# A change to a kernel

A Trainium2 kernel in Tile. Each change is traced through the code before it is run; then its result is given, and at the end why.

## The inputs

From the reference program:

~~~python
D_MODEL = 2048
BATCH = 1
SEQ = 512
DEPTH = 1
CHUNK = 64
LEFT_CHUNKS = 8
BAND = LEFT_CHUNKS + 1
MIX_WIDTH = D_MODEL
ATTN_WIDTH = MIX_WIDTH // 2
POOL_WIDTH = MIX_WIDTH - ATTN_WIDTH
HEAD_DIM = 128
N_HEADS = ATTN_WIDTH // HEAD_DIM
REL_CLIP = 128
POOL_WINDOWS = (2, 4, 8, 16)
N_POOL_GROUPS = len(POOL_WINDOWS)
POOL_GROUP = POOL_WIDTH // N_POOL_GROUPS
IN_WIDTH = 3 * ATTN_WIDTH + POOL_WIDTH
D_FF = 5632
CONV_WIDTH = 3
NORM_EPS = 1e-6
kernel_name = "hybrid_chunked_attn_multiscale_pool_convffn"
_drawn_inputs = setup_inputs
def setup_inputs(seed: int = 0) -> dict:
    key = jax.random.key(seed)
    ks = jax.random.split(key, 16)
    f32 = jnp.float32
    nrm = lambda k, shape, s: jax.random.normal(k, shape, f32) * s
    gain = lambda k, n: 1.0 + 0.02 * jax.random.normal(k, (DEPTH, n), f32)
    return {
        "x": nrm(ks[0], (BATCH, SEQ, D_MODEL), 1.0),
        "pre_mix_g": gain(ks[1], D_MODEL),
        "w_in": nrm(ks[2], (DEPTH, D_MODEL, IN_WIDTH), D_MODEL ** -0.5),
        "rel_bias": nrm(ks[3], (DEPTH, N_HEADS, 2 * REL_CLIP + 1), 0.1),
        "pool_w": nrm(ks[4], (DEPTH, N_POOL_GROUPS, POOL_GROUP, POOL_GROUP), POOL_GROUP ** -0.5),
        "pool_scale": gain(ks[5], POOL_WIDTH),
        "w_o": nrm(ks[6], (DEPTH, MIX_WIDTH, D_MODEL), MIX_WIDTH ** -0.5),
        "post_mix_g": gain(ks[7], D_MODEL),
        "pre_ffn_g": gain(ks[8], D_MODEL),
        "w_up": nrm(ks[9], (DEPTH, D_MODEL, 2 * D_FF), D_MODEL ** -0.5),
        "conv_w": nrm(ks[10], (DEPTH, CONV_WIDTH, 2 * D_FF), CONV_WIDTH ** -0.5),
        "conv_b": nrm(ks[11], (DEPTH, 2 * D_FF), 0.01),
        "w_down": nrm(ks[12], (DEPTH, D_FF, D_MODEL), D_FF ** -0.5),
        "post_ffn_g": gain(ks[13], D_MODEL),
    }
def setup_inputs(seed=0):
    import zlib
    import numpy as np
    out = dict(_drawn_inputs(seed))
    spreads = {}
    factors = {'pre_mix_g': 3.249,
     'rel_bias': 5.425,
     'pool_scale': 3.342,
     'post_mix_g': 3.428,
     'pre_ffn_g': 3.434,
     'conv_b': 6.831,
     'post_ffn_g': 4.813}
    for name, (base, spread) in spreads.items():
        noise = np.random.default_rng([zlib.crc32(name.encode()), seed]).standard_normal(out[name].shape)
        drawn = base * np.exp(spread * noise) if base else spread * noise
        out[name] = __import__('jax').numpy.asarray(drawn.astype(out[name].dtype))
    for name, factor in factors.items():
        out[name] = (out[name] * factor).astype(out[name].dtype)
    return out
~~~

## The kernel

This version passes the check below. Parts that the changes do not touch are left out, as marked.

~~~python
import math
from contextlib import ExitStack
import concourse.bass as bass
import concourse.tile as tile
from concourse import mybir
from concourse._compat import with_exitstack
from concourse.masks import make_identity
F32 = mybir.dt.float32
F32R = mybir.dt.float32r
AF = mybir.ActivationFunctionType
ALU = mybir.AluOpType
AX = mybir.AxisListType
P = 128
S = 512
D = 2048
NT = S // P
KD = D // P
CHUNK = 64
HEADS = 8
DH = 128
ATTN = HEADS * DH
WINDOWS = (2, 4, 8, 16)
F = 5632
KF = F // P
EPS = 1e-6
WARM = 9
NU = KF // 2
EARLY = 5
PAIRED = EARLY - 1
CU = 4
AHEAD = 3
T = S // 2
SCALE = 1.0 / math.sqrt(DH)
PAD = 16
V_PREMIX = 0
V_POSTMIX = V_PREMIX + KD
V_PREFFN = V_POSTMIX + KD
V_PSCALE = V_PREFFN + KD
V_CONV = V_PSCALE + 8
V_ALL = V_CONV + 4 * 2 * KF
def f32(ap):
    return ap.bitcast(F32)
def rows(w, r0, c0, a, b):
    return w[r0:r0 + a * P, c0:c0 + b].rearrange("(a p) c -> p a c", p=P)
class Weights:
    def __init__(self, specs, load, ahead):
        self.specs, self.load, self.ahead, self.tiles, self.used = specs, load, ahead, [], 0
    def prefetch(self, n=None):
        upto = min(len(self.specs), self.used + (self.ahead if n is None else n))
        while len(self.tiles) < upto:
            self.tiles.append(self.load(*self.specs[len(self.tiles)]))
    def get(self, name, ahead=None):
        assert self.specs[self.used][0] == name, (self.specs[self.used][0], name)
        self.used += 1
        self.prefetch(0)
        self.prefetch(ahead)
        tile_, self.tiles[self.used - 1] = self.tiles[self.used - 1], None
        return tile_
@with_exitstack
def encoder_layer(ctx: ExitStack, tc: tile.TileContext, x, xT, vecs, rel, post_mix, post_ffn,
# ... lines 61 to 63 left out
    const = ctx.enter_context(tc.tile_pool(name="const", bufs=1))
    phase = ctx.enter_context(ExitStack())
    big = phase.enter_context(tc.tile_pool(name="big", bufs=1))
    mixing = ctx.enter_context(ExitStack())
    acc = mixing.enter_context(tc.tile_pool(name="acc", bufs=1))
    psum = ctx.enter_context(tc.tile_pool(name="psum", bufs=1, space=bass.MemoryType.PSUM))
    singles = ctx.enter_context(ExitStack())
    def upper(name, stack):
        return stack.enter_context(tc.tile_pool(name=name, bufs=1, space=bass.MemoryType.PSUM, reuse_waits="tile"))
    upper_pool = upper("psb", singles)
    dram = ctx.enter_context(tc.tile_pool(name="dram", bufs=1, space=bass.MemoryType.DRAM))
    cycle = list(range(8))
    def bank(name, at=None):
        if at is None:
            at = cycle.pop(0)
            cycle.append(at)
        pool = psum if at < 2 else upper_pool
        return pool.tile([P, 512], F32, tag=f"ps{at}", bufs=1, name=name)
    def acc8(name, which, dt=F32):
        return acc.tile([P, 2048], dt, tag="acc" + which, bufs=2, name=name)
    def raw4(name):
        return big.tile([P, 1024], F32, tag="raw", bufs=6, name=name)
    def w4(name):
        return big.tile([P, 1024], F32R, tag="w4", bufs=8, name=name)
    vec = const.tile([P, V_ALL], F32, name="vec")
    nc.sync.dma_start(vec[:, :V_CONV], vecs[:, :V_CONV])
    ident = const.tile([P, P], F32, name="ident")
    make_identity(nc, ident)
    ones = const.tile([P, 1], F32, name="ones")
    nc.vector.memset(ones, 1.0)
    early = const.tile([P, P], F32, name="early")
    nc.vector.memset(early, 0.0)
    table = const.tile([P, 1], F32, name="table")
    nc.scalar.activation(table, ones, AF.Copy)
    mhalf = const.tile([P, NT], F32, name="mhalf")
    nc.vector.memset(mhalf, -0.5)
    idle = bank("idle")
    for _ in range(WARM):
        nc.tensor.matmul(idle[:, :P], early, early, start=True, stop=True)
    def col(v, i):
        return vec[:, v + i:v + i + 1]
    def split(hi, lo, src, scale=None):
        if scale is None:
            rounded = nc.scalar.activation(hi, src, AF.Copy)
            nc.vector.tensor_sub(lo, src, f32(hi))
        else:
            rounded = nc.scalar.activation(hi, src, AF.Copy, scale=scale)
            nc.vector.scalar_tensor_tensor(lo, src, scale, f32(hi), op0=ALU.mult, op1=ALU.subtract)
        split.last = rounded.ins
        return rounded.ins
    def load_w(name, src, a, b, ring=w4):
        n = a * b
        raw, hi, lo = raw4(name + "r"), ring(name + "h"), ring(name + "l")
        load_w.last = nc.sync.dma_start(raw[:, :n].rearrange("p (a b) -> p a b", a=a), src).ins
        split(hi[:, :n], lo[:, :n], raw[:, :n])
        return tuple(v[:, :n].rearrange("p (a b) -> p a b", a=a) for v in (hi, lo))
    def mm3(ps, l, r, first, last):
        nc.tensor.matmul(ps, l[0], r[0], start=first, stop=False)
        nc.tensor.matmul(ps, l[0], r[1], start=False, stop=False)
        nc.tensor.matmul(ps, l[1], r[0], start=False, stop=last)
    def whole(name):
        return big.tile([P, 8 * S], F32R, tag="hT", bufs=4, name=name)
    def hT4(name, shape):
        return whole(name).rearrange("p (s a b) -> p s a b", s=2, a=shape)
    def factor8(v, a):
        return v.rearrange("p (a s b) -> p s a b", s=2, a=a)
    def blk(hT, kb, sl=slice(None)):
        return tuple(hT[kb // 4][:, part, kb % 4, sl] for part in range(2))
    def part(w, *idx):
        return tuple(v[(slice(None),) + idx] for v in w)
    def token_sums(ps, squares):
        for t in range(NT):
            nc.tensor.matmul(ps[:, t:t + 1], squares[:, t * P:(t + 1) * P], ones, start=True, stop=True)
    def rstd(r, ssq):
        nc.vector.tensor_scalar(r, ssq, 1.0 / D, EPS, op0=ALU.mult, op1=ALU.add)
        wo_sums.mark = nc.gpsimd.tensor_tensor(r, r, mhalf[:, :r.shape[-1]], op=ALU.pow).ins
    def spread(ps, r):
        for t in range(NT):
            nc.tensor.transpose(ps[:, t * P:(t + 1) * P], r[:, t:t + 1].to_broadcast([P, P]), ident)
    def halves(name, w, c0, a, b):
        n = KD // a
        return [(f"{name}_{i}", rows(w, i * a * P, c0, a, b), a, b) for i in range(n)]
    def head_cols(what, h):
        return {"q": 0, "k": ATTN, "u": 3 * ATTN}[what] + h * P
    def qk_specs(h):
        return halves(f"q{h}", w_in, head_cols("q", h), 8, P), halves(f"k{h}", w_in, head_cols("k", h), 8, P)
    def v_specs(i):
        return halves(f"v{i}", w_in, 2 * ATTN + i * 512, 2, 512)
    def pm_spec(g):
        return [(f"pm{g}", pool_w[g].rearrange("(a p) c -> p a c", p=P), 2, 256)]
# ... lines 154 to 164 left out
    def wo_quarter(m, kh):
        return w_o[kh * ATTN:(kh + 1) * ATTN, m * ATTN:(m + 1) * ATTN]
    wo_sum = {i: dram.tile([ATTN, ATTN], F32, name=f"wo_sum{i}") for i in (5, 7, 6, 3)}
    wo_factor = {1: wo_quarter(0, 0), 2: wo_quarter(0, 1), 4: wo_quarter(1, 1), **wo_sum}
    WO_ORDER = 1, 2, 6, 7, 4, 5, 3
# ... lines 170 to 173 left out
    def wo_sums():
        def piece(src, r):
            return src[r * 256:(r + 1) * 256, :]
        steps = [(5, wo_quarter(1, 1), 0), (7, wo_quarter(0, 0), 0), (5, wo_quarter(1, 0), 1), (7, wo_quarter(1, 0), 1),
                 (6, wo_sum[5], 0), (6, wo_quarter(0, 0), 1), (3, wo_sum[6], 0), (3, wo_quarter(0, 1), 1)]
        for n, src, add in steps:
            for r in range(4):
                if add:
                    with tc.issue_after(wo_sums.mark):
                        nc.gpsimd.dma_start(piece(wo_sum[n], r), piece(src, r), accum_op=ALU.add)
                else:
                    with tc.issue_after(load_w.last):
                        nc.sync.dma_start(piece(wo_sum[n], r), piece(src, r))
                yield
    summing = wo_sums()
    weights = Weights(specs, load_w, 4)
    R = const.tile([P, S], F32, name="R")
    rt = const.tile([P, NT], F32, name="rt")
    const.tile([P, 40], F32, name="place")
    xt = [acc8(f"xT{i}", "AABB"[i]).rearrange("p (a b) -> p a b", a=4) for i in range(4)]
    hT = [hT4(f"hT{i}", 4) for i in range(4)]
    first = {}
    for s in [s for pair in zip(*qk_specs(0)) for s in pair]:
        first[s[0]] = raw4(s[0] + "r"), w4(s[0] + "h"), w4(s[0] + "l")
    ps0 = {what: bank(what + "0") for what in "qk"}
    chunks = {0: 1, 1: 3, 4: 4, 8: 4, 12: 4}
# ... lines 200 to 219 left out
    def mix(kb):
        return mixT[kb // 4][:, kb % 4, :]
    with tc.tile_pool(name="p1", bufs=2, reuse_waits="tile") as p1:
        def t512(tag, dt=F32, bufs=2):
            return p1.tile([P, S], dt, tag=tag, bufs=bufs, name=tag)
# ... lines 225 to 234 left out
        recip = p1.tile([P, len(WINDOWS), PAD], F32, name="recip", bufs=1)
# ... lines 236 to 239 left out
        pth = p1.tile([P, 1408], F32R, tag="pth", bufs=1, name="pth")
        ptl = p1.tile([P, 1408], F32R, tag="ptl", bufs=1, name="ptl")
        PT_AT, PT_Q = (0, 512, 896, 1152), (0, P, 2 * P, 2 * P)
# ... lines 243 to 247 left out
        def keep(what, h, ps):
            f = t512("tmp")
            nc.vector.tensor_mul(f, ps, R)
            hi, lo = t512(what + "h", F32R), t512(what + "l", F32R)
            split(hi, lo, f)
            state[what, h] = hi, lo
        def project(name, between=None):
            ps = bank(name)
            next(summing, None)
            for i in range(2):
                if i and between:
                    between()
                w = weights.get(f"{name}_{i}")
                for j in range(8):
                    kb = 8 * i + j
                    mm3(ps, part(w, j), blk(hT, kb), kb == 0, kb == KD - 1)
            return ps
        def head(what, h):
            keep(what, h, project(f"{what}{h}"))
# ... lines 267 to 279 left out
        def v_keep(i, ps):
            vh, vl = (acc8(f"v{p}{i}", "B", F32R).rearrange("p (a b) -> p a b", a=NT) for p in "hl")
            for t in range(NT):
                split(vh[:, t, :], vl[:, t, :], ps[t], rt[:, t:t + 1])
            state["v"] = vh, vl
        def load_bias(h):
            state["bias", h] = t512("bias", bufs=1)
            nc.sync.dma_start(state["bias", h], rel[h])
        def scores(h):
# ... lines 289 to 295 left out
            for t in range(NT):
# ... lines 297 to 301 left out
                nm = p1.tile([P, 1], F32, tag="st", bufs=16, name="nm")
                nc.vector.tensor_reduce(nm, s[:, :n], axis=AX.X, op=ALU.max, negate=True)
                sm = p1.tile([P, 1], F32, tag="st", bufs=16, name="sm")
                nc.scalar.activation(s[:, :n], s[:, :n], AF.Exp, bias=nm, accum_out=sm)
                rs = p1.tile([P, 1], F32, tag="st", bufs=16, name="rs")
# ... lines 307 to 311 left out
        def turn(h):
            probs = [state.pop(("p", h, t)) for t in range(NT)]
            pts = [bank(f"pt{h}_{k}") for k in range(3)]
            pts = [pts[0], pts[1][:, P:], pts[2][:, 2 * P:], pts[1][:, :P]]
            for k in (0, 1, 3, 2):
                for t in range(k, NT):
                    nc.tensor.transpose(pts[k][:, (t - k) * P:(t - k + 1) * P],
                                        probs[t][:, k * P:(k + 1) * P], ident)
            for k in range(NT):
                n, at = S - k * P, PT_AT[k] + k * P - PT_Q[k]
                split(pth[:, at:at + n], ptl[:, at:at + n], pts[k])
        def values(h):
            ps = bank(f"a{h}")
            d = slice((h % 4) * DH, (h % 4 + 1) * DH)
            for k in range(NT):
                sl = slice(PT_AT[k], PT_AT[k] + S - PT_Q[k])
                mm3(ps[:, PT_Q[k]:], part(state["v"], k, d), (pth[:, sl], ptl[:, sl]), k == 0, k == NT - 1)
            nc.scalar.activation(mix(h), ps, AF.Copy)
        def pool_proj(g, j):
            pool_keep(g, j, project(f"u{2 * g + j}"))
        def pool_keep(g, j, ps):
            w = WINDOWS[g]
            u = p1.tile([P, PAD + S], F32, tag="u", bufs=2, name="u")
# ... lines 335 to 337 left out
            while step < w:
                nxt = p1.tile([P, PAD + S], F32, tag="us", bufs=2, name="us")
# ... lines 340 to 343 left out
            edge = p1.tile([P, PAD], F32, tag="uf", bufs=2, name="uf")
# ... lines 345 to 353 left out
        def pool_mix(g, keep_):
            w = weights.get(f"pm{g}")
            d = [state.pop(("pool", g, a)) for a in range(2)]
            for j in range(2):
                ps = bank(f"pm{g}_{j}", 4 + j if g == 3 else None)
                for a in range(2):
                    mm3(ps, part(w, a, slice(j * P, (j + 1) * P)), d[a], a == 0, a == 1)
                keep_(HEADS + 2 * g + j, ps, col(V_PSCALE, 2 * g + j))
        def keep_mix(kb, ps, scale):
            nc.scalar.activation(mix(kb), ps, AF.Copy, scale=scale)
# ... lines 364 to 367 left out
        def spread1():
            spread(psr, rt)
            nc.vector.tensor_copy(R, psr)
        load_bias(0)
        q1 = project("q1", spread1)
# ... lines 373 to 397 left out
        def quarter(k, t, k0, n):
            kb = 8 * k + k0
            return mixT[kb // 4][:, kb % 4:kb % 4 + n, t * T:(t + 1) * T]
        first_h = [t512("s", F32R, bufs=4) for _ in range(4)]
        first_l = [z[:, a * S:(a + 1) * S] for z in (pth, ptl) for a in range(2)]
        def first_factor(kb, tb):
            at = kb % 2 * T + tb * P
            return tuple(v[kb // 2][:, at:at + P] for v in (first_h, first_l))
# ... lines 406 to 408 left out
        def difference(k0, n):
            b11, b12 = quarter(0, 0, k0, n), quarter(0, 1, k0, n)
            nc.vector.tensor_sub(b11, b11, b12)
        GROUPS = (0, 4), (4, 2), (6, 2)
# ... lines 413 to 421 left out
        for _ in summing:
            pass
        def eight(name, v=None):
            v = factor8(whole(name) if v is None else v, 8)
            return [v[:, :, :4, :], v[:, :, 4:, :]]
        wo_f = {i: eight(f"mf{i}") for i in (2, 6, 5, 3)}
        def put(f, k0, n, v):
            hi, lo = (f[k0 // 4][:, half, k0 % 4:k0 % 4 + n, :] for half in range(2))
            split(hi, lo, v)
        def mf(i, k0, n, v):
            put(wo_f[i], k0, n, v)
        def at(f, kb, sl=slice(None)):
            return tuple(f[kb // 4][:, half, kb % 4, sl] for half in range(2))
        def second(k0, n):
            mf(2, k0, n, quarter(1, 0, k0, n))
        def others(k0, n):
            b11, b12, b21, b22 = (quarter(k, t, k0, n) for k, t in ((0, 0), (0, 1), (1, 0), (1, 1)))
            mf(3, k0, n, b22)
            nc.vector.tensor_sub(b12, b22, b12)
            nc.vector.scalar_tensor_tensor(b22, b11, -1.0, b22, op0=ALU.mult, op1=ALU.subtract)
            mf(6, k0, n, b22)
            mf(5, k0, n, b11)
            nc.vector.scalar_tensor_tensor(b21, b22, -1.0, b21, op0=ALU.mult, op1=ALU.subtract)
# ... lines 445 to 458 left out
        def wo_product(i, cc, ps, between=None):
            for q in range(4):
                w = weights.get(f"wo{i}{cc}_{q}")
                if i == 3:
                    factors.prefetch(4 - len(weights.specs) + weights.used)
                for j in range(2):
                    kb = 2 * q + j
                    for t in range(2):
                        l = first_factor(kb, t) if i == 1 else at(wo_f[i], kb, slice(t * P, (t + 1) * P))
                        mm3(ps[t], l, part(w, j), kb == 0, kb == 7)
                if between:
                    between(q)
        def new_banks(name, at):
            return {(cc, t): bank(f"{name}{cc}{t}", at + 2 * cc + t) for cc in range(2) for t in range(2)}
        X = new_banks("mx", 0)
# ... lines 474 to 481 left out
    NC = (NU - 2) // CU
    H, C = S // 2, D // 2
    gd = [[dram.tile([P, CU, 2, H], F32, name=f"gd{c}_{i}") for i in range(2)] for c in range(NC)]
    gd_last = [dram.tile([P, 2, S], F32, name=f"gd{u}") for u in (NU - 2, NU - 1)]
    sums = {n: dram.tile([2 * P, C], F32, name=f"sum{n}") for n in ("11", "16", "53", "74", "57")}
    ctx.enter_context(tc.tile_pool(name="edge", bufs=1, side="right")).tile([P, 56], F32, name="edge")
    pr = ctx.enter_context(tc.tile_pool(name="pr", bufs=2, side="right", reuse_waits="tile"))
    ps_ = phase.enter_context(tc.tile_pool(name="side", bufs=1, side="right", reuse_waits="tile"))
    later, turns = {}, {}
    def side(name):
        return ps_.tile([P, S], F32, tag="side", bufs=1, name=name)
    def right_tile(tag, name, dt=F32R):
        n = turns[tag] = turns.get(tag, -1) + 1
        if later and n % (2 + LATER[tag]) >= 2:
            return later[tag](name, dt)
        return pr.tile([P, CU, S], dt, tag=tag, bufs=2, name=name)
    LATER = {"raw1": 1, "wh": 2, "wl": 1}
    def raw1(name, dt=F32):
        return right_tile("raw1", name, dt)
    def in_turn(dest, src):
        with tc.issue_after(in_turn.last):
            in_turn.last = nc.sync.dma_start(dest, src).ins
        return in_turn.last
    in_turn.last = load_w.last
    def w_block(j, l, c=0, cs=slice(0, C)):
        r = 256 * CU * c
        return w_down[r:r + 256 * CU, l * C + cs.start:l * C + cs.stop].rearrange(
            "(u j p) n -> p u j n", j=2, p=P)[:, :, j, :]
    wd_sum = {i: dram.tile([P, CU, C], F32, name=f"wd_sum{i}") for i in (5, 7, 6, 4)}
    def wd_sums():
        for n, src, add in ((5, w_block(0, 0), 0), (7, w_block(0, 1), 0), (5, w_block(0, 1), 1), (7, w_block(1, 1), 1),
                            (6, wd_sum[5], 0), (6, w_block(1, 1), 1), (4, wd_sum[6], 0), (4, w_block(1, 0), 1)):
            for u in range(CU):
                if add:
                    with tc.issue_after(factors.last_add):
                        nc.gpsimd.dma_start(wd_sum[n][:, u, :], src[:, u, :], accum_op=ALU.add)
                else:
                    with tc.issue_after(factors.last_load):
                        nc.sync.dma_start(wd_sum[n][:, u, :], src[:, u, :])
                yield
    def right(c, cc):
        cs = slice(cc * S, (cc + 1) * S)
        def load(j, l, ring=None):
            b = (ring or (later["raw2"] if j else raw1))(f"b{j}{l}")
            (nc.sync.dma_start if c else in_turn)(b, w_block(j, l, c, cs))
            return b
        def first_chunk(i):
            if i in (1, 2):
                return ahead.pop((cc, i), None) or load(i - 1, 0, later[f"raw{i}"] if cc else raw1)
            b = (raw1 if i in (7, 3) else later["raw2"])(f"b{i}")
            in_turn(b, w_block(1, 1, c, cs) if i == 3 else wd_sum[i][:, :, cs])
            return b
# ... lines 534 to 551 left out
            hi, lo = right_tile("wh", "bh"), right_tile("wl", "bl")
            split(hi, lo, v)
            order = yield hi, lo
    ORDER, LAST_ORDER = (1, 5, 7, 6, 2, 3, 4), (1, 2, 5, 7, 6, 3, 4)
    def order_of(c, cc):
        return LAST_ORDER if (c, cc) == (NC - 1, 1) else ORDER
    ORDER0 = ((0, 1), (0, 2), (1, 1), (1, 2), *((cc, i) for cc in range(2) for i in (5, 7, 6, 3, 4)))
    DEST = {1: "16", 5: "57", 7: "57", 6: "16", 2: "11", 3: "53", 4: "74"}
    ADDED = {2: 1, 3: 5, 4: 7}
    kept, begun, ahead = {}, set(), {}
    def multiply(l, r):
        ps = [bank(f"p{t}") for t in range(2)]
        for u in range(CU):
            for t in range(2):
                mm3(ps[t], part(l, u, slice(t * P, (t + 1) * P)), part(r, u), u == 0, u == CU - 1)
        return ps
# ... lines 568 to 586 left out
    x2d = [dram.tile([P, D], F32, name=f"x2d{t}") for t in range(2, NT)]
    def hold(tag, name, dt=F32R):
        return pr.tile([P, CU, S], dt, tag=tag, bufs=2, name=name)
    def hold_factor(tag, name):
        return [factor8(hold(tag, f"{name}{i}").rearrange("p a b -> p (a b)"), 4) for i in range(2)]
    def hold_rows(tag, name):
        return [hold(tag, f"{name}{i}", F32).rearrange("p a b -> p (a b)") for i in range(2)]
    class Factors:
        AHEAD, LOOK = 4, 6
        def __init__(self):
# ... lines 597 to 610 left out
            self.last = n - 1
            self.alone = *range(EARLY), n - 1
            self.raw, self.made, self.loaded, self.used = {}, [], 0, 0
            self.held = {"x": [], "r": []}
            self.homes = []
        def block(self, k, m, kh):
            return w_up[k // 2, k % 2, m, kh]
        def source(self, k, i):
            if i == 1:
                return "y"
            if i == 2:
                return "z"
            if i == 7:
                return "v" if k < EARLY else "y"
            if i in (6, 3) and k in (2, 3):
                return "v"
            return "w" if i == 4 and k in self.alone else "x"
        LOADS = {"x": (1, 1), "w": (1, 1), "y": (0, 0), "z": (0, 1), "v": (1, 0), "u": (0, 1)}
        def ahead(self, k, v):
            self.raw[k, "x"] = v
            nc.sync.dma_start(v, self.block(k, 1, 1))
            self.add(k, "x", 1, 0)
        def load(self, k, i):
# ... lines 634 to 637 left out
            held, n = (self.held["x"], 3) if in_x else (self.held["r"], 6)
            if len(held) >= n and held[-n] in self.raw:
                return False
            if in_x and p3 is None:
# ... lines 642 to 651 left out
        def add(self, k, what, m, kh):
            self.last_add = nc.gpsimd.dma_start(self.raw[k, what], self.block(k, m, kh), accum_op=ALU.add).ins
        def make(self, k, i):
            early, what = k < EARLY, self.source(k, i)
            v = self.raw[k, what]
            if i == 6 and k in (2, 3):
                nc.vector.tensor_add(v, v, self.raw.pop((k, "w")))
            if i == 3 and k:
                nc.vector.tensor_add(v, v, self.raw.pop((k, "u" if early else "z")))
            hi, lo = self.homes.pop(0) if self.homes else (w4("wfh"), w4("wfl"))
            split(hi, lo, v)
            if i == 4 and k not in self.alone:
                self.add(k, "x", 1, 0)
# ... lines 665 to 672 left out
            self.made.append(tuple(v.rearrange("p (a b) -> p a b", a=8) for v in (hi, lo)))
        def prefetch(self, n):
            upto = self.used + n + max(0, 2 - self.used)
            while n > 0 and len(self.made) < min(len(self.order), upto):
                self.look(upto + self.LOOK)
                self.make(*self.order[len(self.made)])
            if n > 0:
                self.look(upto + self.LOOK)
        def begin(self, homes):
            self.homes = homes
            while self.homes:
                self.look(len(self.made) + 1)
                self.make(*self.order[len(self.made)])
        def look(self, upto):
            while self.loaded < min(len(self.order), upto) and self.load(*self.order[self.loaded]):
                self.loaded += 1
        def get(self, n=AHEAD):
            self.used += 1
            self.prefetch(0)
            self.prefetch(n)
            v, self.made[self.used - 1] = self.made[self.used - 1], None
            return v
    def flat(v):
        return v.rearrange("p a b -> p (a b)")
    p3, factors = None, Factors()
    banks, gates, zs, t57, pairs = {}, {}, {}, {}, None
    def raw_x(name):
        return p3.tile([P, 1024], F32, tag="x", bufs=3, name=name)
    HOMES = {(0, "12"): 4, (1, "12"): 5, (2, "12"): 6, (3, "12"): 7, (4, "12"): 3,
             (0, "57"): 0, (1, "57"): 1, (2, "57"): 0, (3, "57"): 2,
             (0, "6"): 2, (1, "6"): 4, (2, "6"): 4,
             (0, "34"): 2, (1, "34"): 0, (2, "34"): 5, (3, "34"): 1}
    def half_bank(k, i):
        tag = {5: "57", 7: "57", 1: "12", 2: "12", 6: "6", 3: "34", 4: "34"}[i]
        if (k, i) == (3, 6):
            return banks[2, "6"][0], slice(T, S)
        if (k, tag) not in banks:
            banks[k, tag] = bank(f"q{tag}_{k}", HOMES[k, tag]),
        return banks[k, tag][0], slice(T, S) if i in (7, 2, 4) else slice(0, T)
    def pair_bank(k, i):
        tag = "57" if i in (5, 7) else "34"
        if (k, tag) not in banks:
            n = 2 if tag == "57" else k % 2
            banks[k, tag] = pairs.tile([P, 2, S], F32, tag=f"pair{n}", bufs=1, name=f"q{tag}_{k}")
        return banks[k, tag][:, int(i in (7, 4)), :]
    def begin_z(k):
        z = zs[k] = flat(new_z())
        q12 = banks.pop((k, "12"))[0]
        nc.scalar.activation(z[:, 3 * T:], q12[:, :T], AF.Copy)
        nc.vector.tensor_add(z[:, :T], q12[:, T:], z[:, 3 * T:])
    def begin_one(k):
        z, q1 = flat(new_z()), banks.pop((k, "1"))
        zs[k] = z
        nc.scalar.activation(z[:, 3 * T:], q1[:, :T], AF.Copy)
        nc.vector.tensor_add(z[:, 3 * T:], q1[:, T:], z[:, 3 * T:])
    def begin_two(k):
        z, q2 = zs[k], banks.pop((k, "2"))
        nc.vector.tensor_add(z[:, :T], q2[:, :T], z[:, 3 * T:])
        nc.vector.tensor_add(z[:, :T], q2[:, T:], z[:, :T])
    def keep_pair(k):
        q57 = banks.pop((k, "57"))
        t57[k] = v = side("t57").rearrange("p (a b) -> p a b", a=2)
        nc.scalar.activation(v, q57[:, :, :T], AF.Copy)
        nc.vector.tensor_add(v, q57[:, :, T:], v)
    def finish_six(k):
        z, q6, t = zs[k], banks.pop((k, "6")), t57.pop(k)
        v2 = z[:, 3 * T:]
        for half in range(2):
            nc.vector.tensor_add(v2, q6[:, half * T:(half + 1) * T], v2)
        nc.vector.tensor_add(z[:, T:3 * T].rearrange("p (a b) -> p a b", a=2), t,
                             v2[:, None, :].to_broadcast([P, 2, T]))
        nc.vector.tensor_add(v2, t[:, 0, :], z[:, 2 * T:3 * T])
    def done_bank(k, tag):
        return banks.pop((k, tag))[0]
    def begin_first():
        a, b = zs[0] = R, side("z0")
        q12 = done_bank(0, "12")
        nc.scalar.activation(b[:, T:], q12[:, :T], AF.Copy)
        nc.vector.tensor_add(a[:, :T], q12[:, T:], b[:, T:])
    def keep_first():
        a, b = zs[0]
        q6, q57 = done_bank(0, "6"), done_bank(0, "57")
        nc.vector.tensor_add(b[:, T:], q6[:, :T], b[:, T:])
        nc.vector.tensor_add(a[:, T:], q57[:, :T], b[:, T:])
        nc.vector.tensor_add(b[:, :T], q57[:, T:], b[:, T:])
        nc.vector.tensor_add(b[:, T:], q57[:, :T], b[:, :T])
    def keep_six(k):
        if k not in zs:
            begin_z(k)
        z = zs[k]
        if k == 3:
            q6 = done_bank(2, "6")[:, T:]
        elif k == 2:
            q6 = banks[2, "6"][0]
        else:
            q6 = done_bank(k, "6")
        q57, v2 = done_bank(k, "57"), z[:, 3 * T:]
        nc.vector.tensor_add(v2, q6[:, :T], v2)
        nc.vector.tensor_add(z[:, T:3 * T].rearrange("p (a b) -> p a b", a=2),
                             q57.rearrange("p (a b) -> p a b", a=2),
                             v2[:, None, :].to_broadcast([P, 2, T]))
        nc.vector.tensor_add(v2, q57[:, :T], z[:, 2 * T:3 * T])
    def both(f, kb):
        return f[kb // 4][:, :, kb % 4, :]
    def seven(k, i):
        w = factors.get()
        if k < PAIRED or k == PAIRED and i < 3:
            ps, half = half_bank(k, i)
            for kb in range(8):
                mm3(ps[:, half], part(w, kb), at(h_f[i], kb), kb == 0, kb == 7)
            return
        if i in (1, 2, 6):
            ps = banks[k, str(i)] = bank(f"q{i}_{k}", int(i == 2))
        else:
            ps = pair_bank(k, i)
        def wide(kb):
            nc.tensor.matmul(ps.rearrange("p (a b) -> p a b", a=2), w[0][:, kb], both(h_f[i], kb),
                             start=kb == 0, stop=kb == 7)
        for kb in range(7):
            wide(kb)
        for kb in range(8):
            nc.tensor.matmul(ps[:, :T], w[1][:, kb], at(h_f[i], kb)[0], start=False, stop=False)
        wide(7)
# ... lines 796 to 804 left out
    with tc.tile_pool(name="p2", bufs=1, reuse_waits="tile") as p2:
        ssq = p2.tile([P, NT, 4], F32, name="ssq")
        ssq2 = p2.tile([P, NT, 2], F32, name="ssq2")
        rms = [[p2.tile([P, 1], F32, name=f"r{n}{t}") for t in range(NT)] for n in "mx"]
        def square(t, n, v):
            nc.scalar.activation(side("junk"), v, AF.Square, accum_out=ssq[:, t, n:n + 1])
        def first_half(cc):
            return slice(cc * S, (cc + 1) * S)
        def second_half(cc):
            return slice((2 + cc) * S, (3 + cc) * S)
        def weigh(t, n, v, out):
            if n < 2:
                nc.vector.tensor_mul(out, v, gain[:, n * S:(n + 1) * S])
            else:
                nc.vector.scalar_tensor_tensor(out, v, -1.0, gain[:, n * S:(n + 1) * S], op0=ALU.mult, op1=ALU.mult)
        def mixed(n, cc, t, ps):
            own = slice((2 * cc + t) * S, (2 * cc + t + 1) * S)
            l0, l1 = first_half(cc), second_half(cc)
            if n == 1:
                nc.scalar.activation(pp[:, own], ps, AF.Copy)
            elif n == 2:
                if m[t] is None:
                    m[t] = acc8(f"m{t}", "A")
                v = m[t][:, l0]
                nc.vector.tensor_add(v, ps, pp[:, own])
                square(t, cc, v)
                weigh(t, cc, v, v)
            elif n == 6:
                if m[t + 2] is None:
                    m[t + 2] = acc8(f"m{t + 2}", "B")
                nc.vector.tensor_add(m[t + 2][:, l0], ps, pp[:, own])
            elif n == 7:
                nc.vector.tensor_add(m[t + 2][:, l1], ps, m[t + 2][:, l0])
            else:
                dest, i = {4: (m[t], 2 + cc), 5: (m[t + 2], 2 + cc), 3: (m[t + 2], cc)}[n]
                v = dest[:, i * S:(i + 1) * S]
                nc.vector.tensor_add(v, ps, m[t + 2][:, l1] if n == 4 else v)
                square(t if n == 4 else t + 2, i, v)
                weigh(t, i, v, v)
                if n == 5:
                    nc.vector.tensor_add(m[t + 2][:, l0], ps, m[t + 2][:, l0])
        def rstd2(r, parts):
            nc.vector.reduce_sum(r, parts, axis=AX.X)
            rstd(r, r)
        def load_x(t):
            xs = hold_rows("wl", f"x{t}")
            for j in range(2):
                nc.sync.dma_start(xs[j], x[(2 * t + j) * P:(2 * t + j + 1) * P, :])
            return xs
        def norm(t, j, xs, engines):
            v, r = m[2 * t + j], rms[0][2 * t + j]
            rstd2(r, ssq[:, 2 * t + j, :])
            for c in range(2):
                cs = slice(c * C, (c + 1) * C)
                nc.vector.scalar_tensor_tensor(v[:, cs], v[:, cs], r, xs[j][:, cs], op0=ALU.mult, op1=ALU.add)
                nc.scalar.activation(xs[j][:, cs], v[:, cs], AF.Square, accum_out=ssq2[:, 2 * t + j, c:c + 1])
            r = rms[1][2 * t + j]
            rstd2(r, ssq2[:, 2 * t + j, :])
            xn = hold("wh", f"xn{t}{j}", F32).rearrange("p a b -> p (a b)")
            for c in range(2):
                cs = slice(c * C, (c + 1) * C)
                if engines[c] == "A":
                    nc.scalar.activation(xn[:, cs], v[:, cs], AF.Copy, scale=r)
                else:
                    nc.vector.tensor_scalar_mul(xn[:, cs], v[:, cs], r)
            nc.sync.dma_start(x2d[j] if t else out[j * P:(j + 1) * P, :], v)
            return xn
        def turned(t, xn, first):
            h = [acc8(f"h{k}{t}", "AB"[t]).rearrange("p (a b) -> p a b", a=8) for k in range(2)]
            for q in range(8):
                ps = bank(f"xt{t}_{q}", first + q % (3 if t else 4))
                for i in range(2):
                    for j in range(2):
                        at_ = i * T + j * P
                        nc.tensor.transpose(ps[:, at_:at_ + P], xn[j][:, (2 * q + i) * P:(2 * q + i + 1) * P], ident)
                for i in range(2):
                    kb = 2 * q + i
                    nc.scalar.activation(h[kb // 8][:, kb % 8, :], ps[:, i * T:(i + 1) * T], AF.Copy,
                                         scale=col(V_PREFFN, kb))
                if t == 0 and q % 2:
                    k, k0 = divmod(2 * q - 2, 8)
                    put(gT[0][k], k0, 4, h[k][:, k0:k0 + 4, :])
                yield h
        for (cc, t), ps in X.items():
            mixed(1, cc, t, ps)
        for n, first_bank in ((2, 4), (6, 0), (7, 4), (4, 0)):
            B = new_banks(f"m{n}", first_bank)
# ... lines 892 to 895 left out
            if n == 7:
                xs = load_x(0)
                early_x = hold("raw1", "wx", F32).rearrange("p (j a) b -> p j (a b)", j=2)
                for k in range(2):
                    factors.ahead(k, early_x[:, k, :])
        xn = [norm(0, j, xs, "AA") for j in range(2)]
        xs = load_x(1)
        gT = [[eight(f"gT0{k}") for k in range(2)], None]
        turning = turned(0, xn, 4)
        for n in (5, 3):
            B = new_banks(f"m{n}", 4 if n == 5 else 0)
            for cc in range(2):
                late = (lambda q: h0.append(next(turning))) if n == 3 else None
                h0, ps = [], [B[cc, t] for t in range(2)]
                if (n, cc) == (3, 0):
                    late_h = whole("gT10")
                    homes = late_h.rearrange("p (i s n) -> p i s n", i=2, s=2)
                    factors.begin([(homes[:, i, 0, :], homes[:, i, 1, :]) for i in range(2)])
                if (n, cc) == (3, 1):
                    xn = []
                    def after(t):
                        mixed(3, 1, t, ps[t])
                        xn.append(norm(1, t, xs, "AA"))
                    wo_last(ps, late, after)
                    continue
                wo_product(n, cc, ps, late)
                for t in range(2):
                    mixed(n, cc, t, ps[t])
        gT[1] = [eight("gT10", late_h), eight("gT11")]
        h_f = {1: gT[0][0], 2: gT[0][1], 5: gT[1][0], 3: gT[1][1]}
        turning = turned(1, xn, 0)
        for k, i in factors.order[:2 * EARLY]:
            seven(k, i)
            if (k, i) == (1, 1):
                begin_first()
            for _ in range({(3, 1): 2, (3, 2): 3, (4, 1): 3}.get((k, i), 0)):
                h1 = next(turning)
        h0 = h0[-1]
        for i, tag in ((7, "wl"), (6, "wh"), (4, "raw1")):
            h_f[i] = hold_factor(tag, f"h{i}")
        def pieces(op):
            return [op(*(h[k][:, k0:k0 + 4, :] for k in range(2) for h in (h0, h1))) for k0 in (0, 4)]
        def combine(i, op):
            for k0, v in zip((0, 4), pieces(op)):
                put(h_f[i], k0, 4, v)
        def minus(a, b, out):
            nc.vector.tensor_sub(out, a, b)
            return out
        def minus_sum(a, b, out):
            nc.vector.scalar_tensor_tensor(out, a, -1.0, b, op0=ALU.mult, op1=ALU.subtract)
            return out
        rest = iter(factors.order[2 * EARLY:])
        combine(5, lambda b11, b12, b21, b22: minus(b11, b12, b11))
        combine(7, lambda b11, b12, b21, b22: minus(b22, b12, b12))
        seven(*next(rest))
        combine(6, lambda b11, b12, b21, b22: minus_sum(b11, b22, b11))
        pieces(lambda b11, b12, b21, b22: minus_sum(b11, b21, b21))
        seven(*next(rest))
        combine(3, lambda b11, b12, b21, b22: b22)
        seven(*next(rest))
        seven(*next(rest))
        keep_first()
        combine(4, lambda b11, b12, b21, b22: b21)
    mixing.close()
    p3 = phase.enter_context(tc.tile_pool(name="p3", bufs=2, reuse_waits="tile"))
    def taps(z, b, c):
        v = [col(V_CONV, 4 * b + i) for i in range(4)]
        nc.scalar.activation(c, z, AF.Identity, scale=v[2], bias=v[3])
        nc.vector.scalar_tensor_tensor(c[:, 1:], z[:, :S - 1], v[1], c[:, 1:], op0=ALU.mult, op1=ALU.add)
        nc.vector.scalar_tensor_tensor(c[:, 2:], z[:, :S - 2], v[0], c[:, 2:], op0=ALU.mult, op1=ALU.add)
    def new_z():
        return p3.tile([P, 2, S], F32, tag="z", name="z")
    def gate(u, z):
        a = p3.tile([P, 2, S], F32, tag="ca", name="ca")
        for j in range(2):
            taps(z[j], 2 * u + j, a[:, j, :])
        nc.scalar.activation(flat(a), flat(a), AF.Gelu_apprx_tanh)
        return a
    def product(u, g, z):
        for j in range(2):
            c = p3.tile([P, S], F32, tag="cb", name="cb")
            taps(z[j], KF + 2 * u + j, c)
            nc.vector.tensor_mul(g[:, j, :], g[:, j, :], c)
        if u < NC * CU:
            for i in range(2):
                nc.gpsimd.dma_start(gd[u // CU][i][:, u % CU, :, :], g[:, :, i * H:(i + 1) * H])
        else:
            nc.gpsimd.dma_start(gd_last[u - NC * CU], g)
    def rows_of(z):
        return z if isinstance(z, tuple) else (z[:, :S], z[:, S:])
    def keep_all(k):
        z = zs.pop(k)
        if k == 0:
            q34 = done_bank(k, "34")
            for v, half in ((z[0][:, T:], slice(0, T)), (z[1][:, :T], slice(T, S))):
                nc.vector.tensor_add(v, q34[:, half], v)
        elif k < PAIRED:
            nc.vector.tensor_add(z[:, T:3 * T], done_bank(k, "34"), z[:, T:3 * T])
        else:
            q34, v = banks.pop((k, "34")), z[:, T:3 * T].rearrange("p (a b) -> p a b", a=2)
            for half in range(2):
                nc.vector.tensor_add(v, q34[:, :, half * T:(half + 1) * T], v)
        u = k // 2
        if k % 2:
            product(u, gates.pop(u), rows_of(z))
        else:
            gates[u] = gate(u, rows_of(z))
    def first_left():
        def load(i, j):
            v = raw4(f"a{i}{j}").rearrange("p (u n) -> p u n", u=CU)
            in_turn(v, gd[0][i][:, :, j, :])
            return v
        def parts(v):
            hi, lo = (w4(f"a{p}").rearrange("p (u n) -> p u n", u=CU) for p in "hl")
            split(hi, lo, v)
            return hi, lo
        for j in range(2):
            yield parts(load(0, j))
    for _ in range(2):
        new_z()
    for _ in range(2):
        p3.tile([P, 2, S], F32, tag="ca", name="ca")
    for _ in range(3):
        raw_x("x")
    rights, lefts, firsts = [right(0, cc) for cc in range(2)], first_left(), []
    for r in rights:
        next(r)
    end = factors.last
    def next_first():
        _, i = ORDER0[len(firsts)]
        r = rights[0].send(i)
        firsts.append((i, next(lefts), r))
    up_banks, done = ctx.enter_context(ExitStack()), {}
    summing = wd_sums()
    for k, i in rest:
        if k == PAIRED and pairs is None:
            begin_z(k)
            singles.close()
            pairs = up_banks.enter_context(
                tc.tile_pool(name="pairs", bufs=1, space=bass.MemoryType.PSUM, reuse_waits="tile"))
            for n in (1, 2, 0):
                pairs.tile([P, 2, S], F32, tag=f"pair{n}", bufs=1, name="place")
        seven(k, i)
        if k > PAIRED and i == 1:
            begin_one(k)
        if k > PAIRED and i == 2:
            begin_two(k)
        done.setdefault(k, set()).add(i)
        if i == 1 and k > EARLY:
            next(summing, None)
        if k >= PAIRED and i in (5, 7) and {5, 7} <= done[k]:
            keep_pair(k)
        if (k, i) == (end, 7):
# ... lines 1049 to 1057 left out
        if i == 6:
            if k == 3:
                keep_six(2)
            if k < PAIRED:
                keep_six(k)
            elif k < end:
                finish_six(k)
            if k == 1:
                begin_z(2)
        if i == (4 if k < 2 else 3):
            keep_all(k)
            if k == 1:
                begin_z(3)
    up_banks.close()
    upper_pool = upper("psb", ctx)
    for n in range(2, 8):
        bank("place", n)
    cycle[:] = 4, 5, 0, 6, 7, 1, 2, 3
    firsts = [(i, multiply(l, r)) for i, l, r in firsts]
    phase.close()
    with tc.tile_pool(name="p4", bufs=2, reuse_waits="tile") as p4:
        def ring(tag, shape, n):
            return lambda name, dt=F32: p4.tile([P, *shape], dt, tag=tag, bufs=n, name=name)
# ... lines 1081 to 1089 left out
        def left(c):
            def load(i):
                g = half_g(f"gc{i}")
                (nc.sync.dma_start if c else in_turn)(g, gd[c][i])
                return [g[:, :, j, :] for j in range(2)]
# ... lines 1095 to 1097 left out
            while True:
# ... lines 1099 to 1112 left out
                hi, lo = slot_h("ah", F32R), slot_l("al", F32R)
                split(hi, lo, v[i])
                i = yield hi, lo
        def factors():
            nonlocal right_split
            for c in range(NC):
# ... lines 1119 to 1125 left out
                for cc, i in [(cc, i) for cc in range(2) for i in order_of(c, cc)] if c else ORDER0[2:]:
                    r = rs[cc].send(i)
                    right_split = split.last
                    if i not in made:
                        made[i] = ls.send(i)
                    yield c, cc, i, made[i], r
        ready, right_split = [], None
        def next_product():
            c, cc, i, l, r = ready.pop(0)
            keep_product(c, cc, i, multiply(l, r))
# ... lines 1136 to 1144 left out
        def last_g(i):
            v, hi, lo = scratch("gr"), slot_h("gh", F32R), slot_l("gl", F32R)
            v, hi, lo = (t.rearrange("p a b -> p (a b)").rearrange("p (j n) -> p j n", j=2) for t in (v, hi, lo))
            nc.sync.dma_start(v, gd_last[i])
            split(hi, lo, v)
            return hi, lo
        def last_w(i, cb, both):
            v = (slot_h, slot_l)[i]("wr").rearrange("p a b -> p (a b)").rearrange("p (j n) -> p j n", j=2)
            nc.sync.dma_start(v, rows(w_down, 256 * (NU - 2 + i), 512 * cb, 2, 512))
            hi, lo = both[:, :2, :], both[:, 2:, :]
            split(hi, lo, v)
            return hi, lo
# ... lines 1157 to 1163 left out
        def row(ring_, name):
            return ring_(name).rearrange("p a b -> p (a b)")
# ... lines 1166 to 1168 left out
        def load_sum(n, t, dest=None):
            if dest is None:
                dest = row((slot_h, slot_l)[t], f"sum{n}{t}")
            nc.sync.dma_start(dest, sums[n][t * P:(t + 1) * P, :])
            return dest
        y = [ring_(f"y{t}").rearrange("p a b -> p (a b)") if t < 2 else
             ring_(f"y{t}").rearrange("p a b c -> p (a b c)") for t, ring_ in enumerate((raw2, raw2, half_g, half_g))]
        def last_block(ps, i, t, cols):
            cb = cols.start // 512
            cs = slice(cols.start - cb * 512, cols.stop - cb * 512)
            for j in range(2):
                mm3(ps, part(gs[i], j, slice(t * P, (t + 1) * P)), part(ws[i, cb], j, cs),
                    i == j == 0, i == j == 1)
        def blocks(t):
            sizes = [512] * 3 + ([256] * 2 if t == NT - 1 else [512])
            ends = [sum(sizes[:i + 1]) for i in range(len(sizes))]
            return [slice(e - n, e) for e, n in zip(ends, sizes)]
        def piece(tag, bufs, n=S):
            return p4.tile([P, n], F32, tag=tag, bufs=bufs, name=tag)
# ... lines 1188 to 1227 left out
        def minus_both(v, a, b):
            nc.vector.scalar_tensor_tensor(v, a, -1.0, b, op0=ALU.mult, op1=ALU.subtract)
# ... lines 1230 to 1257 left out
def kernel(x, pre_mix_g, w_in, rel_bias, pool_w, pool_scale, w_o, post_mix_g,
# ... lines 1259 to 1266 left out
    def cols(v):
        return v.reshape(-1, P).T
# ... lines 1269 to 1275 left out
    ins = {
        "x": x[0], "xT": x[0].T, "vecs": vecs, "rel": rel, "post_mix": post_mix_g[0], "post_ffn": post_ffn_g[0],
        "w_in": w_in[0], "pool_w": pool_w[0], "w_o": w_o[0], "w_up": up_blocks, "w_down": w_down[0],
    }
    nc = bacc.Bacc("TRN2", target_bir_lowering=False, num_devices=1)
    arrays, aps = {}, []
    for name, a in ins.items():
        a = np.ascontiguousarray(a)
        arrays[f"in_{name}"] = a
        aps.append(nc.dram_tensor(f"in_{name}", a.shape, mybir.dt.from_np(a.dtype), kind="ExternalInput").ap())
    out = nc.dram_tensor("out_0", (S, D), F32, kind="ExternalOutput").ap()
# ... lines 1287 to 1291 left out
~~~

## The check

Each version is built for the chip and then run in the instruction-level simulator with its race detector on. The run must end, and the outputs must be finite and agree with the reference within bounds. A version can fail by a data race, a semaphore race, a deadlock, NaN or inf, wrong values, a read of memory that it has not written, or a refusal by the build. The simulator fills memory that was never written with NaN and refuses most reads of bytes that still belong to an earlier tile. Tile gives a tile its slot at its first write; tiles of one tag take their slots in the order in which the code first writes them, while other ready work may be reordered; a deadlock over slots is found when the kernel is built.

## Change 1, to the kernel above

~~~diff
--- before.py
+++ after.py
@@ -105,7 +105,7 @@
     def split(hi, lo, src, scale=None):
         if scale is None:
             rounded = nc.scalar.activation(hi, src, AF.Copy)
-            nc.vector.tensor_sub(lo, src, f32(hi))
+            split.low = nc.vector.tensor_sub(lo, src, f32(hi)).ins
         else:
             rounded = nc.scalar.activation(hi, src, AF.Copy, scale=scale)
             nc.vector.scalar_tensor_tensor(lo, src, scale, f32(hi), op0=ALU.mult, op1=ALU.subtract)
@@ -698,10 +698,10 @@
     banks, gates, zs, t57, pairs = {}, {}, {}, {}, None
     def raw_x(name):
         return p3.tile([P, 1024], F32, tag="x", bufs=3, name=name)
-    HOMES = {(0, "12"): 4, (1, "12"): 5, (2, "12"): 6, (3, "12"): 7, (4, "12"): 3,
-             (0, "57"): 0, (1, "57"): 1, (2, "57"): 0, (3, "57"): 2,
+    HOMES = {(0, "12"): 4, (1, "12"): 5, (2, "12"): 6, (3, "12"): 7, (4, "12"): 1,
+             (0, "57"): 0, (1, "57"): 3, (2, "57"): 0, (3, "57"): 2,
              (0, "6"): 2, (1, "6"): 4, (2, "6"): 4,
-             (0, "34"): 2, (1, "34"): 0, (2, "34"): 5, (3, "34"): 1}
+             (0, "34"): 2, (1, "34"): 0, (2, "34"): 5, (3, "34"): 3}
     def half_bank(k, i):
         tag = {5: "57", 7: "57", 1: "12", 2: "12", 6: "6", 3: "34", 4: "34"}[i]
         if (k, i) == (3, 6):
@@ -723,7 +723,7 @@
     def begin_one(k):
         z, q1 = flat(new_z()), banks.pop((k, "1"))
         zs[k] = z
-        nc.scalar.activation(z[:, 3 * T:], q1[:, :T], AF.Copy)
+        begin_one.copied = nc.scalar.activation(z[:, 3 * T:], q1[:, :T], AF.Copy).ins
         nc.vector.tensor_add(z[:, 3 * T:], q1[:, T:], z[:, 3 * T:])
     def begin_two(k):
         z, q2 = zs[k], banks.pop((k, "2"))
@@ -755,7 +755,7 @@
         nc.vector.tensor_add(b[:, T:], q6[:, :T], b[:, T:])
         nc.vector.tensor_add(a[:, T:], q57[:, :T], b[:, T:])
         nc.vector.tensor_add(b[:, :T], q57[:, T:], b[:, T:])
-        nc.vector.tensor_add(b[:, T:], q57[:, :T], b[:, :T])
+        return nc.vector.tensor_add(b[:, T:], q57[:, :T], b[:, :T]).ins
     def keep_six(k):
         if k not in zs:
             begin_z(k)
@@ -775,7 +775,7 @@
     def both(f, kb):
         return f[kb // 4][:, :, kb % 4, :]
     def seven(k, i):
-        w = factors.get()
+        w = factors.get(Factors.AHEAD - {(PAIRED, 7): 1, (EARLY, 1): 2}.get((k, i), 0))
         if k < PAIRED or k == PAIRED and i < 3:
             ps, half = half_bank(k, i)
             for kb in range(8):
@@ -869,10 +869,10 @@
                     nc.vector.tensor_scalar_mul(xn[:, cs], v[:, cs], r)
             nc.sync.dma_start(x2d[j] if t else out[j * P:(j + 1) * P, :], v)
             return xn
-        def turned(t, xn, first):
+        def turned(t, xn, homes):
             h = [acc8(f"h{k}{t}", "AB"[t]).rearrange("p (a b) -> p a b", a=8) for k in range(2)]
             for q in range(8):
-                ps = bank(f"xt{t}_{q}", first + q % (3 if t else 4))
+                ps = bank(f"xt{t}_{q}", homes[q % len(homes)])
                 for i in range(2):
                     for j in range(2):
                         at_ = i * T + j * P
@@ -901,7 +901,7 @@
         xn = [norm(0, j, xs, "AA") for j in range(2)]
         xs = load_x(1)
         gT = [[eight(f"gT0{k}") for k in range(2)], None]
-        turning = turned(0, xn, 4)
+        turning = turned(0, xn, (4, 5, 6, 7))
         for n in (5, 3):
             B = new_banks(f"m{n}", 4 if n == 5 else 0)
             for cc in range(2):
@@ -923,7 +923,7 @@
                     mixed(n, cc, t, ps[t])
         gT[1] = [eight("gT10", late_h), eight("gT11")]
         h_f = {1: gT[0][0], 2: gT[0][1], 5: gT[1][0], 3: gT[1][1]}
-        turning = turned(1, xn, 0)
+        turning = turned(1, xn, (0, 2, 3))
         for k, i in factors.order[:2 * EARLY]:
             seven(k, i)
             if (k, i) == (1, 1):
@@ -949,13 +949,14 @@
         combine(7, lambda b11, b12, b21, b22: minus(b22, b12, b12))
         seven(*next(rest))
         combine(6, lambda b11, b12, b21, b22: minus_sum(b11, b22, b11))
-        pieces(lambda b11, b12, b21, b22: minus_sum(b11, b21, b21))
+        with tc.issue_after(split.low):
+            pieces(lambda b11, b12, b21, b22: minus_sum(b11, b21, b21))
         seven(*next(rest))
         combine(3, lambda b11, b12, b21, b22: b22)
         seven(*next(rest))
         seven(*next(rest))
-        keep_first()
-        combine(4, lambda b11, b12, b21, b22: b21)
+        with tc.issue_after(keep_first()):
+            combine(4, lambda b11, b12, b21, b22: b21)
     mixing.close()
     p3 = phase.enter_context(tc.tile_pool(name="p3", bufs=2, reuse_waits="tile"))
     def taps(z, b, c):
@@ -995,7 +996,13 @@
             q34, v = banks.pop((k, "34")), z[:, T:3 * T].rearrange("p (a b) -> p a b", a=2)
             for half in range(2):
                 nc.vector.tensor_add(v, q34[:, :, half * T:(half + 1) * T], v)
+        if k == 2:
+            zs["kept"] = z
+            return
         u = k // 2
+        if k == 3:
+            gates[u] = gate(u, rows_of(zs.pop("kept")))
+            begin_z(PAIRED)
         if k % 2:
             product(u, gates.pop(u), rows_of(z))
         else:
@@ -1029,7 +1036,6 @@
     summing = wd_sums()
     for k, i in rest:
         if k == PAIRED and pairs is None:
-            begin_z(k)
             singles.close()
             pairs = up_banks.enter_context(
                 tc.tile_pool(name="pairs", bufs=1, space=bass.MemoryType.PSUM, reuse_waits="tile"))
@@ -1038,6 +1044,9 @@
         seven(k, i)
         if k > PAIRED and i == 1:
             begin_one(k)
+            if k == EARLY:
+                with tc.issue_after(begin_one.copied):
+                    factors.prefetch(Factors.AHEAD - 1)
         if k > PAIRED and i == 2:
             begin_two(k)
         done.setdefault(k, set()).add(i)
~~~

### Trace

Step 1. The hunks, in order.
- `split` without a scale stores the low-part subtraction as `split.low`. Operands are unchanged.
- `HOMES`: (4,"12") goes 3→1, (1,"57") 1→3, (3,"34") 1→3. These are PSUM tags ps1 and ps3.
- `begin_one` records its ScalarE copy as `begin_one.copied`.
- `keep_first` returns its last VectorE add.
- `seven` asks `factors.get` for 3 ahead at (4,7) and 2 ahead at (5,1), instead of 4.
- `turned` takes a list of banks. Token half 0 keeps 4, 5, 6, 7. Half 1 goes from 0, 1, 2 to 0, 2, 3.
- `issue_after(split.low)` surrounds the second `pieces`, and `issue_after(keep_first())` surrounds `combine(4, ...)`.
- `keep_all(2)` stores z under `zs["kept"]` and returns. `keep_all(3)` runs that gate, then `begin_z(PAIRED)`.
- `begin_z(k)` before `singles.close()` goes away.
- After `begin_one(5)`, a `factors.prefetch(3)` runs under `issue_after(begin_one.copied)`.

Step 2. Bank 1, in code order. `new_banks("m3", 0)` puts (cc 0, t 1) in ps1, and `mixed(3, ...)` reads it (the inside of wo_last is left out). The next writer is `seven(4, 1)` through `half_bank`. Could a transpose of `turned(1, ...)` want ps1 while (4,"12") holds it? Its eight tiles take `homes[q % 3]`: 0, 2, 3, 0, 2, 3, 0, 2. None is 1. The trips are 2 at (3,1), 3 at (3,2) and 3 at (4,1), so all eight come out. Under the old list, ps1 with (4,"12") would have clashed; the new list removes that. The former tenants (1,"57") and (3,"34") have both left ps1. Its next printed user is `bank("q2_5", 1)` at (5,2), which needs `begin_z(4)` to have read the tile.

Step 3. Bank 3, in code order: m3 (1,1), xt1_2, xt1_5, (1,"57"), (3,"34"). The ScalarE activations in `turned` read xt1_5 before (1,"57") needs the slot. (1,"57") is popped and read in `keep_six(1)`, which needs only k = 1 products. (3,"34") is written at (3,4) and (3,3) and read by `keep_all(3)`. Nothing that reads (1,"57") waits for (3,"34"), so the one slot of ps3 has no cycle.

Step 4. Accumulation bits. `mm3(..., kb == 0, kb == 7)` starts each half with a clear of the bank's bits. The Trainium skill's PSUM page says the clear covers the whole 2 KiB bank, bits only, leaving data. Each half finishes its 24 matmuls before the next half starts: (4,1) before (4,2), (3,4) and (3,3) one after the other. A finished half keeps its data, so moving banks changes no sum.

Step 5. Closing the upper pool. `singles.close()` gives up banks 2 to 7, and `pairs` lays three two-bank tiles there. Formerly `begin_z(4)` read ps3 just before the close. Is (4,"12") now read too late? It sits in ps1 of `psum`, which stays open, so the close cannot take it. (3,"34") now lies in the closing pool. Its read in `keep_all(3)` is safe if it is traced before the first k = 4 product of `rest`. The order is built in `__init__`, which is left out. The printed code points to k = 0..3 before 4: `half_bank` serves k < PAIRED from the single banks, and (2,"34") in ps5 already relies on the same order. With `reuse_waits="tile"`, the pair tile over bank 3 waits for that tile's readers. This stays the one point on unseen order.

Step 6. Is zs[4] there when read? `finish_six(4)` reads `zs[4]` at (4,6). `keep_all(3)` creates it, on the same ordering as Step 5. `banks.pop((4, "12"))` finds the tuple from (4,1). There is exactly one call of `begin_z(4)`, since the old one is removed, so no double pop.

Step 7. The z ring has two slots. First writes are z1 in `keep_six(1)`, z2 at `begin_z(2)`, z3 after `keep_all(1)`, z4 in `keep_all(3)`, z5 in `begin_one(5)`. z2 now lives until its gate. With z2 and z3 live, does z4 block anything needed to free z2? The code writes `gate(u, rows_of(zs.pop("kept")))` first and `begin_z(PAIRED)` second. The gate reads z2 by ScalarE Identity and VectorE taps and writes a "ca" tile, needing neither z4 nor bank 1. z4 takes z2's slot; z3 is freed by `product` after it, and z5 takes that. No third live z appears, and the ring closes.

Step 8. Values of the delayed gate. `keep_all(2)` completes its add from (2,"34") before storing. u = 3 // 2 = 1, and `gates[1]` is set before `product(1, gates.pop(1), ...)`. Nothing printed writes z2 in between. The "kept" key is popped once. "ca" has two slots, and u = 0's gate is consumed at `keep_all(1)`.

Step 9. `issue_after(split.low)`. The last `split` in `combine(6, ...)` has no scale, so `split.low` is its second VectorE subtraction. The block's adds rewrite b21 from b11, which `combine(6)` has made. The edges point to an earlier VectorE instruction, and that one does not read the new b21. Data and order agree.

Step 10. `issue_after(keep_first())`. The argument is evaluated first, so keep_first's adds are outside the block. Only VectorE instructions of `combine(4)` wait, namely the low parts. Do keep_first's inputs need h_f[4]? It reads q12, q6 and q57 of k = 0, fed by i = 1, 2, 5, 7, 6. No 4 is among them. Even if (0,"34") wants ps2 after q6, for that slot it waits for keep_first, not for `combine(4)`. No cycle.

Step 11. Reduced prefetch. At (4,7), `upto` = used + 3; the next get returns to used + 4 and makes two factors. At (5,1), used + 2, then `prefetch(3)` makes one more. The current factor is always already made, as two or more stay ahead. `look(upto + LOOK)` still runs six past. load and make are partly left out, but the printed guard `held[-n] in self.raw` is unchanged, and fewer makes accompany fewer loads.

Step 12. The ring at (5,1). w4 has eight slots, four factors. The factor made in the block is the third after the current one, so it takes the slots of the factor before (5,1), whose matmuls are earlier. Its ScalarE copy follows `begin_one.copied`, which waits for the (5,1) matmuls, bank 0 and z5's slot. Those matmuls need the current factor only, made earlier. The new edge closes no loop. `begin_one.copied` is set on the line above, and `k == EARLY` is inside `k > PAIRED`, so the name exists.

Step 13. Weighing. No operand type changes, and no SBUF or PSUM tile is added. The riskiest new access is the read of (3,"34") in bank 3 near the pool close. `keep_all(3)` reads it, and (2,"34") in ps5 already depends on a comparable order. (4,"12") is protected by `pool = psum if at < 2`. The residual doubt is the unseen product order and scheduling around the added edges. The forecast is that the version passes.

Verdict before the run: it passes the check (chance of passing: 82 in 100).

### Result

The version passed the check.

## Why change 1 passed

A near version deadlocked:

~~~text
DeadlockException: Deadlock detected!
Tile wv_5219 (needed by I-5220, InstDMACopy from kernel.py::503) is waiting for a slot of tag 'raw' of pool 'big' (bufs=6); all of that tag's slots are held by wu_4993, wv_4887, ww_5044, ww_5097, ww_5146, ww_5185.
Tile xt1_7_5090 (needed by I-5091, InstMatmult from kernel.py::882) is waiting for a slot of tag 'ps1' of pool 'psum' (bufs=1); all of that tag's slots are held by q12_4_5051.
Tile wfh_5099 (needed by I-5101, InstActivation from kernel.py::107) is waiting for a slot of tag 'w4' of pool 'big' (bufs=8); all of that tag's slots are held by wfh_4919, wfh_4947, wfh_4995, wfh_5046, wfl_4920, wfl_4948, wfl_4996, wfl_5047.
[cut]
~~~

From that version to this one (the hunks that bear on the fault; 4 others are left out):

~~~diff
--- before.py
+++ after.py
@@ -873,8 +870,8 @@
             nc.sync.dma_start(x2d[j] if t else out[j * P:(j + 1) * P, :], v)
             return xn
-        def turned(t, xn, first):
+        def turned(t, xn, homes):
             h = [acc8(f"h{k}{t}", "AB"[t]).rearrange("p (a b) -> p a b", a=8) for k in range(2)]
             for q in range(8):
-                ps = bank(f"xt{t}_{q}", first + q % (3 if t else 4))
+                ps = bank(f"xt{t}_{q}", homes[q % len(homes)])
                 for i in range(2):
                     for j in range(2):
@@ -927,5 +924,5 @@
         gT[1] = [eight("gT10", late_h), eight("gT11")]
         h_f = {1: gT[0][0], 2: gT[0][1], 5: gT[1][0], 3: gT[1][1]}
-        turning = turned(1, xn, 0)
+        turning = turned(1, xn, (0, 2, 3))
         for k, i in factors.order[:2 * EARLY]:
             seven(k, i)
~~~

The easiest place to break was PSUM tag `ps1`, now the home of (4,"12"). `seven(4, 1)` writes that tile first. The last three transposed tiles, xt1_5 to xt1_7, follow it in the code. `turned(1, xn, (0, 2, 3))` gives them banks 3, 0 and 2, so none needs `ps1`.

The near version had `turned(1, xn, 0)` with `first + q % (3 if t else 4)`. For q = 7 that is bank 1. Its message shows this: `xt1_7_5090` waits for `ps1`, held by `q12_4_5051`. The only reader that frees q12_4 is `begin_z(PAIRED)`. Where the near version called it is not printed, but in the printed code it needs a z tile from `p3`, opened after `mixing.close()`. Before that come the products and combines that need h1, hence xt1_7. The waits on `w4` and `raw` are likely the pile-up behind it.

Moving `begin_z(PAIRED)` into `keep_all(3)` does not alone remove this cycle, since that is still after the transposes (not run). The rule: a one-slot tag is handed on in code order of first writes, and only after the holder's readers. The code and the message give it.

On a chip. No chip run of this version is shown, and a pass in the simulator leaves that open.

The trace in hindsight. Step 2 decided it: eight tiles on 0, 2, 3, 0, 2, 3, 0, 2, and a clash under the old list.

Step 10, "It reads q12, q6 and q57 of k = 0", is false: `keep_first` reads q6 and q57; `begin_first` read q12.

Step 11, "the next get returns to used + 4 and makes two factors", cannot stand with "`prefetch(3)` makes one more". After a get of 4 ahead, both 2 and 3 ahead at (5,1) make none. One is made only if (4,7) comes directly before (5,1), and then that next get makes none.

Step 5 rested on the left-out product order, and Step 12's slot count on that adjacency. The pass settles the doubts over bank 3 at the pool close and the added edges, in the simulator only.

To carry over. When an accumulator with a late reader moves to another one-slot PSUM tag, list every tile of that tag first written after it in code order, running modulo-chosen banks to the last trip, and check that none is needed before that reader.
